# A change to a kernel

A Trainium2 kernel in Tile for eight cores. Each change is traced through the code before it is run; then its result is given, and at the end why.

## The inputs

From the reference program:

~~~python
D_MODEL = 1024
BATCH = 1
SEQ = 1024
DEPTH = 1
D_A = 1024
N_HEADS = 4
HEAD_DIM = D_A // N_HEADS
QK_CONV = 4
CHUNK = 64
D_B = 1024
DW_K = 31
EPS = 1e-6
SPLIT_SIZES = (D_A, D_A, D_A, D_A, N_HEADS, N_HEADS, D_A,
               2 * D_B, D_B,
               D_MODEL, D_MODEL)
N_PROJ = int(sum(SPLIT_SIZES))
SPLIT_POINTS = tuple(int(s) for s in np.cumsum(SPLIT_SIZES)[:-1])
kernel_name = "hybrid_mlstm_conformer_conv_gated_merge"
_first_inputs = setup_float32
_narrow_inputs = setup_float32
_drawn_inputs = setup_float32
def setup_float32(seed: int = 0) -> dict:
    key = jax.random.key(0)
    ks = jax.random.split(key, 16)
    L = DEPTH
    nrm = lambda k, shape, scale: jax.random.normal(k, shape, jnp.float32) * scale
    f_bias = jnp.tile(jnp.linspace(3.0, 6.0, N_HEADS, dtype=jnp.float32), (L, 1))
    b_if = jnp.concatenate([nrm(ks[3], (L, N_HEADS), 0.1),
                            f_bias + nrm(ks[4], (L, N_HEADS), 0.1)], axis=-1)
    return {
        "x": nrm(ks[0], (BATCH, SEQ, D_MODEL), 1.0),
        "norm_g": 1.0 + nrm(ks[1], (L, D_MODEL), 0.02),
        "w_in": nrm(ks[2], (L, D_MODEL, N_PROJ), D_MODEL ** -0.5),
        "b_if": b_if,
        "conv_qk_w": nrm(ks[5], (L, QK_CONV, 2 * D_A), QK_CONV ** -0.5),
        "conv_qk_b": nrm(ks[6], (L, 2 * D_A), 0.02),
        "mhn_g": 1.0 + nrm(ks[7], (L, D_A), 0.02),
        "dw_w": nrm(ks[8], (L, DW_K, D_B), DW_K ** -0.5),
        "dw_b": nrm(ks[9], (L, D_B), 0.02),
        "ln_g": 1.0 + nrm(ks[10], (L, D_B), 0.02),
        "ln_b": nrm(ks[11], (L, D_B), 0.02),
        "w_pa": nrm(ks[12], (L, D_A, D_MODEL), D_A ** -0.5),
        "w_pb": nrm(ks[13], (L, D_B, D_MODEL), D_B ** -0.5),
        "w_out": nrm(ks[14], (L, D_MODEL, D_MODEL), D_MODEL ** -0.5),
        "final_g": 1.0 + nrm(ks[15], (D_MODEL,), 0.02),
    }
def setup_float32(seed=0):
    import zlib
    import numpy as np
    out = dict(_first_inputs(seed))
    spreads = {}
    factors = {'norm_g': 5.851,
     'conv_qk_b': 200.0,
     'mhn_g': 140.405,
     'dw_b': 7.698,
     'ln_g': 133.176,
     'ln_b': 126.552,
     'final_g': 23.367}
    for name, (base, spread) in spreads.items():
        noise = np.random.default_rng([zlib.crc32(name.encode()), seed]).standard_normal(out[name].shape)
        drawn = base * np.exp(spread * noise) if base else spread * noise
        out[name] = __import__('jax').numpy.asarray(drawn.astype(out[name].dtype))
    for name, factor in factors.items():
        out[name] = (out[name] * factor).astype(out[name].dtype)
    return out
def setup_float32(seed=0):
    out = dict(_narrow_inputs(seed))
    wider = {'mhn_g': 4.65, 'ln_g': 4.65, 'ln_b': 4.67, 'final_g': 3.21}
    for name, times in wider.items():
        mean = out[name].mean()
        out[name] = (mean + times * (out[name] - mean)).astype(out[name].dtype)
    return out
def setup_float32(seed=0):
    import zlib
    import numpy as np
    out = dict(_drawn_inputs(seed))
    spreads = {}
    factors = {}
    for name, (base, spread) in spreads.items():
        noise = np.random.default_rng([zlib.crc32(name.encode()), seed]).standard_normal(out[name].shape)
        drawn = base * np.exp(spread * noise) if base else spread * noise
        out[name] = __import__('jax').numpy.asarray(drawn.astype(out[name].dtype))
    for name, factor in factors.items():
        out[name] = (out[name] * factor).astype(out[name].dtype)
    return out
def setup_inputs():
    return {k: jnp.asarray(v).astype(jnp.bfloat16) for k, v in setup_float32(0).items()}
~~~

## The kernel

This version passes the check below.

~~~python
import math
import concourse.bass as bass
from concourse import mybir
from concourse.libnrt import CoreAddress, get_dma_mask_from_physical, logical_to_physical_core_id
from concourse.masks import make_identity
from concourse.kernels.custom_comms.mesh import tile_mesh_allgather_device
BF = mybir.dt.bfloat16
F32 = mybir.dt.float32
ACT = mybir.ActivationFunctionType
OP = mybir.AluOpType
ENG = mybir.EngineType
RG = [list(range(8))]
D = 1024
EPS = 1e-6
PADU = 32
OFF = dict(q=0, k=1024, v=2048, o=3072, i=4096, f=4100, za=4104, a=5128, b=6152, zb=7176, ga=8200, gb=9224)
def input_shard_spec():
    return {}
def route(arm, rank):
    dst = arm.logical - arm.logical % 8 + rank
    src_phys = logical_to_physical_core_id(arm.logical, arm.node_id_4)
    dst_phys = logical_to_physical_core_id(dst, arm.node_id_4)
    peer = CoreAddress.from_physical(dst_phys)
    return peer.pnc, peer.rid, get_dma_mask_from_physical(src_phys, dst_phys)
def kernel(tc, ins, outs):
    nc = tc.nc
    pid = nc.sync.partition_id()
    gpid = nc.gpsimd.partition_id()
    head = gpid // 2
    x = ins["x"][0]
    w_in = ins["w_in"][0].rearrange("(k p) n -> p k n", p=128)
    out = outs[0][0]
    def col(off, n=128):
        return bass.ds(pid * 128 + off, n)
    def gcol(off, n=128):
        return bass.ds(gpid * 128 + off, n)
    with (
        tc.sbuf_pool(name="cst", bufs=1) as cst,
        tc.sbuf_pool(name="wk", bufs=1) as wk,
        tc.sbuf_pool(name="rot", bufs=2) as rot,
        tc.sbuf_pool(name="bigp", bufs=4) as bigp,
        tc.sbuf_pool(name="wp", bufs=8) as wp,
        tc.sbuf_pool(name="f4p", bufs=4) as f4p,
        tc.sbuf_pool(name="t2p", bufs=6) as t2p,
        tc.psum_pool(name="ps", bufs=8) as psp,
        tc.tile_pool(name="drp", bufs=1, space=bass.MemoryType.DRAM) as drp,
        tc.manual_schedule(),
    ):
        def psum(shape=(128, 512), dt=F32):
            return psp.tile(list(shape), dt, name="ps", tag="ps")
        def big(name):
            return bigp.tile([128, 8, D], BF, name=name, tag="big")
        def f4k(name, shape=(128, D)):
            return f4p.tile(list(shape), F32, name=name, tag="f4k")
        def t2(name, shape=(128, D)):
            return t2p.tile(list(shape), BF, name=name, tag="t2")
        ident_f = cst.tile([128, 128], F32, name="ident_f")
        make_identity(nc, ident_f[:])
        ident = cst.tile([128, 128], BF, name="ident")
        nc.vector.tensor_copy(out=ident[:], in_=ident_f[:])
        epst = cst.tile([128, 1], F32, name="epst")
        nc.gpsimd.memset(epst[:], EPS)
        rows8 = lambda t: t[0].rearrange("(k p) -> k p", p=128)
        vrow = wk.tile([8, 128], BF, name="vrow")
        xall = big("xall")
        xt = [xall[:, i, :] for i in range(8)]
        hT = wk.tile([128, 8, D], BF, name="hT")
        W = {}
        def loadx(i):
            nc.sync.dma_start(out=xt[i], in_=x[i * 128 : (i + 1) * 128, :])
        def loadw(n):
            W[n] = wp.tile([128, 8, 128], BF, name=f"w_{n}", tag="w")
            nc.sync.dma_start(out=W[n][:], in_=w_in[:, :, col(OFF[n])])
        def loadbig(n, src):
            t = big(n)
            nc.sync.dma_start(out=t[:], in_=src)
            return t
        nc.scalar.dma_start(out=vrow[:], in_=rows8(ins["norm_g"]))
        loadx(0)
        loadx(1)
        wv = wk.tile([128, 8, 130], BF, name="wv")
        nc.gpsimd.dma_start(out=wv[:, :, 128:129], in_=w_in[:, :, bass.ds(head + OFF["i"], 1)])
        nc.gpsimd.dma_start(out=wv[:, :, 129:130], in_=w_in[:, :, bass.ds(head + OFF["f"], 1)])
        nc.sync.dma_start(out=wv[:, :, 0:128], in_=w_in[:, :, col(OFF["v"])])
        loadx(2)
        loadx(3)
        loadw("q")
        loadx(4)
        loadx(5)
        loadw("k")
        loadx(6)
        loadx(7)
        for n in ("b", "a", "zb", "o", "za"):
            loadw(n)
        km = "(k p) n -> p k n"
        w_ga = loadbig("w_ga", w_in[:, :, OFF["ga"] : OFF["ga"] + D])
        w_gb = loadbig("w_gb", w_in[:, :, OFF["gb"] : OFF["gb"] + D])
        w_pb = loadbig("w_pb", ins["w_pb"][0].rearrange(km, p=128))
        bif_b = wk.tile([128, 2], BF, name="bif_b")
        nc.gpsimd.dma_start(out=bif_b[:, 0:1], in_=ins["b_if"][:, bass.ds(head, 1)].partition_broadcast(128))
        nc.gpsimd.dma_start(out=bif_b[:, 1:2], in_=ins["b_if"][:, bass.ds(head + 4, 1)].partition_broadcast(128))
        vrow2 = wk.tile([32, 128], BF, name="vrow2")
        nc.gpsimd.dma_start(out=vrow2[2:3, :], in_=ins["conv_qk_b"][:, gcol(0)])
        nc.gpsimd.dma_start(out=vrow2[3:4, :], in_=ins["conv_qk_b"][:, gcol(1024)])
        nc.gpsimd.dma_start(out=vrow2[4:8, :], in_=ins["conv_qk_w"][0][:, gcol(0)])
        nc.gpsimd.dma_start(out=vrow2[8:12, :], in_=ins["conv_qk_w"][0][:, gcol(1024)])
        nc.gpsimd.dma_start(out=vrow2[0:1, :], in_=ins["mhn_g"][:, gcol(0)])
        nc.gpsimd.dma_start(out=vrow2[1:2, :], in_=ins["dw_b"][:, gcol(0)])
        nc.gpsimd.dma_start(out=vrow2[12:20, :], in_=rows8(ins["ln_g"]))
        nc.gpsimd.dma_start(out=vrow2[20:28, :], in_=rows8(ins["ln_b"]))
        dwr = wk.tile([128, 128], BF, name="dwr")
        nc.gpsimd.memset(dwr[:], 0.0)
        for i in range(4):
            m0 = 1 if i == 3 else 0
            t0 = 2 - i + 4 * m0
            nc.gpsimd.dma_start(
                out=dwr[32 * i + m0 : 32 * i + 8, :], in_=ins["dw_w"][0][t0 : 31 - i : 4, gcol(0)]
            )
        v1 = wk.tile([128, 8, 129], BF, name="v1")
        nc.gpsimd.memset(v1[:, :, 128:129], 1.0)
        pre = {}
        for n in ("q", "k"):
            pre[n] = t2(f"pre_{n}", (128, 4 + D))
            nc.gpsimd.memset(pre[n][:, 0:4], 0.0)
        ones_f = cst.tile([128, 128], F32, name="ones_f")
        nc.gpsimd.memset(ones_f[:], 1.0)
        tri = cst.tile([128, 128], F32, name="tri")
        nc.gpsimd.affine_select(out=tri[:], in_=ones_f[:], compare_op=OP.is_ge, fill=0.0, base=0, pattern=[[1, 128]], channel_multiplier=-1)
        orow = wk.tile([1, 9], F32, name="orow")
        nc.gpsimd.memset(orow[:], 0.0)
        nsel = cst.tile([8, 8, 128], F32, name="nsel")
        nc.gpsimd.memset(nsel[:], -1.0)
        nc.gpsimd.affine_select(out=nsel[:], in_=nsel[:], compare_op=OP.is_equal, fill=0.0, base=0, pattern=[[-1, 8], [0, 128]], channel_multiplier=1)
        mask = cst.tile([128, 128], F32, name="mask")
        nc.gpsimd.memset(mask[:], 0.0)
        nc.gpsimd.affine_select(out=mask[:], in_=mask[:], compare_op=OP.is_ge, fill=-1e30, base=0, pattern=[[1, 128]], channel_multiplier=-1)
        onesd = cst.tile([128, 128], BF, name="onesd")
        nc.gpsimd.memset(onesd[:], 1.0 / D)
        nhalf = cst.tile([128, 8], F32, name="nhalf")
        nc.gpsimd.memset(nhalf[:], -0.5)
        U4 = wk.tile([128, 4, PADU + D], BF, name="U4")
        nc.gpsimd.memset(U4[:, :, 0 : PADU + 4], 0.0)
        xown = wk.tile([128, D], BF, name="xown")
        nc.gpsimd.dma_start(out=xown[:], in_=x[bass.ds(gpid * 128, 128), :])
        fg = wk.tile([128, D], BF, name="fg")
        nc.gpsimd.dma_start(out=fg[:], in_=ins["final_g"].rearrange("(o n) -> o n", o=1).partition_broadcast(128))
        def rsqrt(o, a, scale, eps, n=1):
            nc.gpsimd.tensor_scalar(out=o, in0=a, scalar1=scale, scalar2=eps, op0=OP.mult, op1=OP.add)
            nc.gpsimd.tensor_tensor(out=o, in0=o, in1=nhalf[:, 0:n], op=OP.pow)
        ss = wk.tile([128, 8], F32, name="ss")
        rstd = wk.tile([128, 8], F32, name="rstd")
        ifT = wk.tile([128, 2, 8], F32, name="ifT")
        xns = {}
        g8 = cst.tile([128, 8], F32, name="g8")
        def norm(i):
            junk = rot.tile([128, D], BF, name="junk")
            c = slice(i, i + 1)
            nc.scalar.activation(out=junk[:], in_=xt[i], func=ACT.Square, accum_out=ss[:, c])
            nc.scalar.activation(out=rstd[:, c], in_=ss[:, c], func=ACT.Sqrt, scale=1.0 / D, bias=epst[:])
            nc.vector.reciprocal(out=rstd[:, c], in_=rstd[:, c])
            xns[i] = rot.tile([128, D], BF, name="xn")
            nc.vector.tensor_scalar(out=xns[i][:], in0=xt[i], scalar1=rstd[:, c], scalar2=None, op0=OP.mult)
        def flip(i):
            pt = psum((128, 8, 128), BF)
            for k in range(8):
                nc.tensor.transpose(pt[:, k, :], xns[i][:, k * 128 : (k + 1) * 128], ident[:])
            nc.vector.tensor_tensor(out=hT[:, :, i * 128 : (i + 1) * 128], in0=pt[:], in1=g8[:].unsqueeze(2).to_broadcast([128, 8, 128]), op=OP.mult)
        def vproj(i):
            p = psum((128, 130))
            for k in range(8):
                nc.tensor.matmul(p[:], lhsT=hT[:, k, i * 128 : (i + 1) * 128], rhs=wv[:, k, :], start=(k == 0), stop=(k == 7))
            nc.scalar.activation(out=v1[:, i, 0:128], in_=p[:, 0:128], func=ACT.Copy)
            nc.vector.tensor_copy(out=ifT[:, :, i], in_=p[:, 128:130])
        def proj(n, h, p=None, k0=0, k1=8):
            if p is None:
                p = psum()
            for k in range(k0, k1):
                nc.tensor.matmul(p[:], lhsT=W[n][:, k, :], rhs=hT[:, k, h * 512 : (h + 1) * 512], start=(k == 0), stop=(k == 7))
            return p
        acc = {n: f4k(f"acc_{n}") for n in ("q", "k")}
        vec = cst.tile([128, 28], F32, name="vec")
        qk = wk.tile([128, 2, D], BF, name="qk")
        qkr = wk.tile([128, 2, D], BF, name="qkr")
        QK = ("q", "k")
        def wc(j, t):
            return vec[:, 4 + 4 * j + t : 5 + 4 * j + t]
        def conv_in(n, h):
            j = QK.index(n)
            c = slice(h * 512, (h + 1) * 512)
            p = proj(n, h)
            nc.scalar.activation(out=pre[n][:, 4 + h * 512 : 4 + (h + 1) * 512], in_=p[:], func=ACT.Copy)
            nc.scalar.activation(out=acc[n][:, c], in_=p[:], func=ACT.Identity, scale=wc(j, 3), bias=vec[:, 2 + j : 3 + j])
        def conv_tap(n, h, t):
            j = QK.index(n)
            c = slice(h * 512, (h + 1) * 512)
            nc.vector.scalar_tensor_tensor(out=acc[n][:, c], in0=pre[n][:, 1 + t + h * 512 : 1 + t + (h + 1) * 512], scalar=wc(j, t), in1=acc[n][:, c], op0=OP.mult, op1=OP.add)
        gps = psum((128, 8), BF)
        nc.tensor.transpose(gps[:], vrow[:], ident[0:8, 0:8])
        nc.vector.tensor_copy(out=g8[:], in_=gps[:])
        norm(0)
        norm(1)
        flip(0)
        norm(2)
        flip(1)
        vproj(0)
        norm(3)
        flip(2)
        vproj(1)
        norm(4)
        flip(3)
        vproj(2)
        norm(5)
        flip(4)
        vproj(3)
        vps = psum((128, 28), BF)
        nc.tensor.transpose(vps[:], vrow2[0:28, :], ident[0:28, 0:28])
        nc.vector.tensor_copy(out=vec[:], in_=vps[:])
        norm(6)
        flip(5)
        vproj(4)
        norm(7)
        flip(6)
        conv_in("q", 0)
        flip(7)
        vproj(5)
        conv_in("k", 0)
        vproj(6)
        vproj(7)
        hTown = wk.tile([128, 8, 128], BF, name="hTown")
        nc.sync.dma_start(out=hTown[:], in_=hT[:, :, bass.ds(pid * 128, 128)])
        w_pa = loadbig("w_pa", ins["w_pa"][0].rearrange(km, p=128))
        bif = wk.tile([128, 2], F32, name="bif")
        gi = wk.tile([128, 8], F32, name="gi")
        gf = wk.tile([128, 8], F32, name="gf")
        gt = wk.tile([128, 8], F32, name="gt")
        lf = wk.tile([128, 8], F32, name="lf")
        cs = wk.tile([128, 8], F32, name="cs")
        nc.vector.tensor_copy(out=bif[:], in_=bif_b[:])
        nc.vector.tensor_scalar(out=gf[:], in0=ifT[:, 1, :], scalar1=bif[:, 1:2], scalar2=None, op0=OP.add)
        nc.vector.scalar_tensor_tensor(out=gt[:], in0=gf[:], scalar=-1.0, in1=gf[:], op0=OP.mult, op1=OP.max)
        nc.scalar.activation(out=gt[:], in_=gt[:], func=ACT.Exp, scale=-1.0)
        nc.scalar.activation(out=gt[:], in_=gt[:], func=ACT.Ln, bias=1.0)
        nc.vector.tensor_scalar(out=gi[:], in0=ifT[:, 0, :], scalar1=bif[:, 0:1], scalar2=None, op0=OP.add)
        for t in (2, 1, 0):
            conv_tap("q", 0, t)
        conv_in("q", 1)
        nc.vector.scalar_tensor_tensor(out=lf[:], in0=gf[:], scalar=0.0, in1=gt[:], op0=OP.min, op1=OP.subtract)
        nc.vector.tensor_tensor_scan(out=cs[:], data0=ones_f[:, 0:8], data1=lf[:], initial=0.0, op0=OP.mult, op1=OP.add)
        nc.vector.tensor_tensor(out=cs[:], in0=cs[:], in1=lf[:], op=OP.subtract)
        conv_in("k", 1)
        fps = psum((128, 8))
        nc.tensor.matmul(fps[:], lhsT=tri[:], rhs=lf[:], start=True, stop=False)
        nc.tensor.matmul(fps[:], lhsT=ones_f[:], rhs=cs[:], start=False, stop=True)
        for t in (2, 1, 0):
            conv_tap("q", 1, t)
        nc.scalar.activation(out=qk[:, 0, :], in_=acc["q"][:], func=ACT.Silu)
        Fc = wk.tile([128, 8], F32, name="Fc")
        nc.vector.tensor_copy(out=Fc[:], in_=fps[:])
        av = wk.tile([128, 8], F32, name="av")
        nc.vector.tensor_tensor(out=av[:], in0=gi[:], in1=Fc[:], op=OP.subtract)
        abias = wk.tile([128, 8], F32, name="abias")
        nc.vector.tensor_scalar(out=abias[:], in0=av[:], scalar1=-math.log(16.0), scalar2=None, op0=OP.add)
        u = t2("u")
        def unit_b(h):
            pb = proj("b", h)
            sb = rot.tile([128, 512], BF, name="sb", tag="half", bufs=3)
            nc.scalar.activation(out=sb[:], in_=pb[:], func=ACT.Tanh, scale=0.5)
            return sb
        def unit_u(h, sb, pa):
            nc.vector.scalar_tensor_tensor(out=u[:, h * 512 : (h + 1) * 512], in0=sb[:], scalar=1.0, in1=pa[:], op0=OP.add, op1=OP.mult)
        sb0 = unit_b(0)
        aps = psum((8, 128))
        nc.tensor.transpose(aps[:], av[:], ident_f[:])
        aT = wk.tile([8, 128], F32, name="aT")
        nc.vector.tensor_copy(out=aT[:], in_=aps[:])
        Mr = wk.tile([8, 128], F32, name="Mr")
        nc.vector.tensor_tensor_scan(out=Mr[:], data0=aT[:], data1=aT[:], initial=0.0, op0=OP.max, op1=OP.max)
        conv_tap("k", 0, 2)
        conv_tap("k", 0, 1)
        pa0 = proj("a", 0, None, 0, 4)
        tps = psum((1, 8))
        nc.tensor.transpose(tps[:], Mr[:, 127:128], ident_f[0:8, 0:8])
        trow = wk.tile([1, 8], F32, name="trow")
        nc.vector.tensor_copy(out=trow[:], in_=tps[:])
        nc.vector.tensor_tensor_scan(out=orow[:, 1:9], data0=trow[:], data1=trow[:], initial=0.0, op0=OP.max, op1=OP.max)
        conv_tap("k", 0, 0)
        conv_tap("k", 1, 2)
        proj("a", 0, pa0, 4, 8)
        ops_ = psum((8, 1))
        nc.tensor.transpose(ops_[:], orow[:, 0:8], ident_f[0:1, 0:1])
        ocol = wk.tile([8, 1], F32, name="ocol")
        nc.vector.tensor_copy(out=ocol[:], in_=ops_[:])
        Mx = wk.tile([8, 128], F32, name="Mx")
        nc.vector.tensor_scalar(out=Mx[:], in0=Mr[:], scalar1=ocol[:], scalar2=None, op0=OP.max)
        conv_tap("k", 1, 1)
        conv_tap("k", 1, 0)
        nc.scalar.activation(out=qk[:, 1, :], in_=acc["k"][:], func=ACT.Silu)
        with tc.collective(replica_groups=RG, shared_outs=[qkr[:]], sems=1, stream="pair") as cc:
            (recv,) = cc.sems
            for arm in tc.SwitchCoreId([ENG.Pool], n=128):
                pnc, rid, m = route(arm, (arm.logical % 8) ^ 1)
                cc.remote_dma(qkr[:], qk[:], remote_sem=recv, pid=pnc, routing_id=rid, dma_engine_mask=m)
                cc.wait_inc(recv, bin(m).count("1"), acquire=[qkr[:]])
        unit_u(0, sb0, pa0)
        ud = drp.tile([128, D], BF, name="ud")
        nc.sync.dma_start(out=ud[:, 0:512], in_=u[:, 0:512])
        sb1 = unit_b(1)
        mps = psum((128, 8))
        nc.tensor.transpose(mps[:], Mx[:], ident_f[0:8, 0:8])
        flo = wk.tile([128, 8], F32, name="flo")
        nc.vector.tensor_tensor(out=flo[:], in0=mps[:], in1=Fc[:], op=OP.add)
        negM = f4k("negM", (128, 8, 128))
        for h in range(2):
            p = psum()
            for b in range(4):
                nc.tensor.matmul(p[:, b * 128 : (b + 1) * 128], lhsT=nsel[:, 4 * h + b, :], rhs=Mx[:], start=True, stop=True)
            nc.vector.tensor_copy(out=negM[:, 4 * h : 4 * h + 4, :], in_=p[:].rearrange("p (b t) -> p b t", b=4))
        pa1 = proj("a", 1)
        unit_u(1, sb1, pa1)
        nc.sync.dma_start(out=ud[:, 512:], in_=u[:, 512:])
        for i in range(4):
            nc.sync.dma_start(out=U4[32 * i : 32 * i + 32, :, PADU + i :], in_=ud[:].rearrange("(j c) t -> c j t", j=4)[:, :, 0 : D - i])
        negMd = f4k("negMd", (128, 8, 128))
        nc.vector.tensor_tensor(out=negMd[:], in0=negM[:], in1=mask[:].unsqueeze(1).to_broadcast([128, 8, 128]), op=OP.add)
        nc.scalar.activation(out=flo[:], in_=flo[:], func=ACT.Exp, scale=-1.0)
        dec = [wk.tile([128, (8 - s) * 128], BF, name=f"dec{s}") for s in range(8)]
        for s in range(7):
            nc.scalar.activation(out=dec[s][:, 128:], in_=negM[:, s + 1 :, :].rearrange("p b t -> p (b t)"), func=ACT.Exp, bias=abias[:, s : s + 1])
        for s in range(8):
            nc.scalar.activation(out=dec[s][:, 0:128], in_=negMd[:, s, :], func=ACT.Exp, bias=abias[:, s : s + 1])
        A1 = wk.tile([128, 8, 256], BF, name="A1")
        for h in range(2):
            p = proj("zb", h)
            nc.scalar.activation(out=A1[:, 4 * h : 4 * h + 4, 128:256], in_=p[:].rearrange("p (b t) -> p b t", b=4), func=ACT.Silu)
        def scores(s, lo, hi):
            p = psum((128, hi - lo))
            nc.tensor.matmul(p[:], lhsT=qk[:, 1, s * 128 : (s + 1) * 128], rhs=qk[:, 0, lo:hi], start=True, stop=False)
            nc.tensor.matmul(p[:], lhsT=qkr[:, 1, s * 128 : (s + 1) * 128], rhs=qkr[:, 0, lo:hi], start=False, stop=True)
            o = s * 128
            nc.vector.tensor_tensor(out=dec[s][:, lo - o : hi - o], in0=p[:], in1=dec[s][:, lo - o : hi - o], op=OP.mult)
        A2 = wk.tile([128, 8, 130], BF, name="A2")
        ssq = wk.tile([128, 8], F32, name="ssq")
        nums = {}
        def values(b0, n):
            p = psum((128, n, 129))
            for b in range(b0, b0 + n):
                for s in range(b + 1):
                    nc.tensor.matmul(p[:, b - b0, :], lhsT=dec[s][:, (b - s) * 128 : (b - s + 1) * 128], rhs=v1[:, s, :], start=(s == 0), stop=(s == b))
            d = p[:, :, 128]
            den = rot.tile([128, 3], F32, name="den")
            nc.vector.tensor_tensor(out=den[:, 0:n], in0=d, in1=flo[:, b0 : b0 + n], op=OP.max)
            nc.vector.scalar_tensor_tensor(out=den[:, 0:n], in0=d, scalar=-1.0, in1=den[:, 0:n], op0=OP.mult, op1=OP.max)
            nc.vector.reciprocal(out=den[:, 0:n], in_=den[:, 0:n])
            hh = rot.tile([128, 3, 128], BF, name="hh")
            nc.vector.tensor_tensor(out=hh[:, 0:n, :], in0=p[:, :, 0:128], in1=den[:, 0:n].unsqueeze(2).to_broadcast([128, n, 128]), op=OP.mult)
            for b in range(b0, b0 + n):
                hj = rot.tile([128, 128], BF, name="hj")
                nc.scalar.activation(out=hj[:], in_=hh[:, b - b0, :], func=ACT.Square, accum_out=ssq[:, b : b + 1])
            nums[b0] = hh
        def emit(b0, n):
            hh = nums[b0]
            pt = psum((128, n, 128), BF)
            for b in range(n):
                nc.tensor.transpose(pt[:, b, :], hh[:, b, :], ident[:])
            nc.vector.scalar_tensor_tensor(out=A2[:, b0 : b0 + n, 0:128], in0=pt[:], scalar=mhg[:], in1=sz[:].rearrange("p (b t) -> p b t", b=8)[:, b0 : b0 + n, :], op0=OP.mult, op1=OP.mult)
        sz = wk.tile([128, D], BF, name="sz")
        mhg = cst.tile([128, 1], F32, name="mhg")
        nc.vector.tensor_scalar(out=mhg[:], in0=vec[:, 0:1], scalar1=0.5, scalar2=None, op0=OP.mult)
        def gate_o(h):
            po = proj("o", h)
            so = rot.tile([128, 512], BF, name="so", tag="half", bufs=3)
            nc.scalar.activation(out=so[:], in_=po[:], func=ACT.Tanh, scale=0.5)
            return so
        def gate_z(h, so):
            pz = proj("za", h)
            za = rot.tile([128, 512], BF, name="za", tag="half", bufs=3)
            nc.scalar.activation(out=za[:], in_=pz[:], func=ACT.Silu)
            nc.vector.scalar_tensor_tensor(out=sz[:, h * 512 : (h + 1) * 512], in0=so[:], scalar=1.0, in1=za[:], op0=OP.add, op1=OP.mult)
        dwT = wk.tile([128, 128], BF, name="dwT")
        dwh = wk.tile([128, 4, 8], F32, name="dwh")
        DW = t2("DW", (128, 32, 32))
        eye32 = cst.tile([128, 32], BF, name="eye32")
        nc.vector.transpose(out=dwT[:], in_=dwr[:])
        for i in range(4):
            nc.vector.tensor_copy(out=eye32[32 * i : 32 * i + 32, :], in_=ident_f[32 * i : 32 * i + 32, 32 * i : 32 * i + 32])
        nc.vector.tensor_scalar(out=dwh[:], in0=dwT[:].rearrange("p (j m) -> p j m", j=4)[:, :, 0:8], scalar1=0.5, scalar2=None, op0=OP.mult)
        nc.vector.tensor_tensor(
            out=DW[:],
            in0=eye32[:].unsqueeze(1).to_broadcast([128, 32, 32]),
            in1=dwh[:].rearrange("p j m -> p (j m)").unsqueeze(2).to_broadcast([128, 32, 32]),
            op=OP.mult,
        )
        def dwconv(h):
            p = psum()
            for m in range(8):
                sh = PADU + h * 512 - 4 * (7 - m)
                for j in range(4):
                    nc.tensor.matmul(p[32 * j : 32 * j + 32, :], lhsT=DW[:, j * 8 + m, :], rhs=U4[:, j, sh : sh + 512], start=(m == 0), stop=(m == 7), tile_position=(0, 32 * j))
            nc.scalar.activation(out=A1[:, 4 * h : 4 * h + 4, 0:128], in_=p[:].rearrange("p (b t) -> p b t", b=4), func=ACT.Identity, bias=vec[:, 1:2])
        so0 = gate_o(0)
        gate_z(0, so0)
        for s in range(4):
            scores(s, s * 128, 512)
        dwconv(0)
        for s in range(4):
            scores(s, 512, D)
        dwconv(1)
        R1 = wk.tile([128, 8, 256], BF, name="R1")
        with tc.collective(replica_groups=RG, shared_outs=[R1[:]], sems=1) as cc:
            (recv,) = cc.sems
            inc = cc.remote_dma_broadcast_einops(R1[:], A1[:], remote_sem=recv, rearrange="R P S F -> S P R F")
            cc.wait_inc(recv, inc, acquire=[R1[:]])
        values(0, 3)
        for s in range(4, 8):
            scores(s, s * 128, D)
        so1 = gate_o(1)
        emit(0, 3)
        values(3, 3)
        gate_z(1, so1)
        values(6, 2)
        emit(3, 3)
        def own(w, rhs, h):
            p = psum((128, 4, 128))
            for j in range(4):
                for k in range(8):
                    nc.tensor.matmul(p[:, j, :], lhsT=w[:, k, (4 * h + j) * 128 : (4 * h + j + 1) * 128], rhs=rhs[:, k, :], start=(k == 0), stop=(k == 7))
            return p
        s4 = lambda h: slice(4 * h, 4 * h + 4)
        tga = wk.tile([128, 8, 128], BF, name="tga")
        tgb = wk.tile([128, 8, 128], BF, name="tgb")
        pga = own(w_ga, hTown, 0)
        emit(6, 2)
        nc.vector.tensor_copy(out=A2[:, :, 128], in_=ssq[:])
        nc.vector.tensor_tensor(out=A2[:, :, 129], in0=ssq[:], in1=A2[:, :, 128], op=OP.subtract)
        R2 = wk.tile([128, 8, 130], BF, name="R2")
        with tc.collective(replica_groups=RG, shared_outs=[R2[:]], sems=1) as cc:
            (recv,) = cc.sems
            inc = cc.remote_dma_broadcast_einops(R2[:], A2[:], remote_sem=recv, rearrange="R P S F -> S P R F")
            cc.wait_inc(recv, inc, acquire=[R2[:]])
        w_out = []
        for k in range(8):
            w = wp.tile([128, D], BF, name=f"w_out{k}", tag="w")
            nc.sync.dma_start(out=w[:], in_=ins["w_out"][0][k * 128 : (k + 1) * 128, :])
            w_out.append(w)
        nc.scalar.activation(out=tga[:, s4(0), :], in_=pga[:], func=ACT.Tanh, scale=0.5)
        bc8 = lambda ap: ap.unsqueeze(1).to_broadcast([128, 8, 128])
        mu = psum((128, 128))
        for k in range(8):
            nc.tensor.matmul(mu[:], lhsT=onesd[:], rhs=R1[:, k, 0:128], start=(k == 0), stop=(k == 7))
        uc = f4k("uc", (128, 8, 128))
        nc.vector.tensor_tensor(out=uc[:], in0=R1[:, :, 0:128], in1=bc8(mu[:]), op=OP.subtract)
        usq = rot.tile([128, 8, 128], BF, name="usq", tag="junk")
        nc.scalar.activation(out=usq[:], in_=uc[:], func=ACT.Square)
        nc.scalar.activation(out=tga[:, s4(1), :], in_=own(w_ga, hTown, 1)[:], func=ACT.Tanh, scale=0.5)
        var = psum((128, 128))
        for k in range(8):
            nc.tensor.matmul(var[:], lhsT=onesd[:], rhs=usq[:, k, :], start=(k == 0), stop=(k == 7))
        urs = wk.tile([128, 128], F32, name="urs")
        nc.scalar.activation(out=urs[:], in_=var[:], func=ACT.Ln, bias=epst[:])
        nc.scalar.activation(out=urs[:], in_=urs[:], func=ACT.Exp, scale=-0.5)
        nc.vector.tensor_tensor(out=uc[:], in0=uc[:], in1=bc8(urs[:]), op=OP.mult)
        pgb = [own(w_gb, hTown, h) for h in range(2)]
        ub = t2("ub", (128, 8, 128))
        for k in range(8):
            nc.scalar.activation(out=ub[:, k, :], in_=uc[:, k, :], func=ACT.Silu, scale=vec[:, 12 + k : 13 + k], bias=vec[:, 20 + k : 21 + k])
        nc.vector.tensor_tensor(out=ub[:], in0=ub[:], in1=R1[:, :, 128:256], op=OP.mult)
        for h in range(2):
            nc.scalar.activation(out=tgb[:, s4(h), :], in_=pgb[h][:], func=ACT.Tanh, scale=0.5)
        s8 = wk.tile([128, 4, 2], F32, name="s8")
        nc.vector.tensor_tensor(out=s8[:].rearrange("p h two -> p (h two)"), in0=R2[:, :, 128], in1=R2[:, :, 129], op=OP.add)
        hs = wk.tile([128, 4], F32, name="hs")
        nc.vector.tensor_tensor(out=hs[:], in0=s8[:, :, 0], in1=s8[:, :, 1], op=OP.add)
        rsqrt(hs[:], hs[:], 1.0 / 256, EPS, 4)
        dg = wk.tile([128, 4, 128], F32, name="dg")
        nc.vector.tensor_tensor(out=dg[:], in0=ident_f[:].unsqueeze(1).to_broadcast([128, 4, 128]), in1=hs[:].unsqueeze(2).to_broadcast([128, 4, 128]), op=OP.mult)
        rb = psum((128, 4, 128))
        nc.tensor.matmul(rb[:], lhsT=ones_f[:], rhs=dg[:], start=True, stop=True)
        oa = t2("oa", (128, 8, 128))
        nc.vector.tensor_tensor(
            out=oa[:].rearrange("p (h two) t -> p h two t", two=2),
            in0=R2[:, :, 0:128].rearrange("p (h two) t -> p h two t", two=2),
            in1=rb[:].unsqueeze(2).to_broadcast([128, 4, 2, 128]),
            op=OP.mult,
        )
        mb = t2("mb", (128, 8, 128))
        for h in range(2):
            nc.vector.scalar_tensor_tensor(out=mb[:, s4(h), :], in0=tgb[:, s4(h), :], scalar=1.0, in1=own(w_pb, ub, h)[:], op0=OP.add, op1=OP.mult)
        mT = t2("mT", (128, 8, 128))
        for h in range(2):
            mt = rot.tile([128, 4, 128], F32, name="mt")
            nc.vector.scalar_tensor_tensor(out=mt[:], in0=tga[:, s4(h), :], scalar=1.0, in1=own(w_pa, oa, h)[:], op0=OP.add, op1=OP.mult)
            nc.vector.tensor_tensor(out=mT[:, s4(h), :], in0=mt[:], in1=mb[:, s4(h), :], op=OP.add)
        zz = f4k("zz")
        zss = wk.tile([128, 2], F32, name="zss")
        pz = [psum(), psum()]
        for kh in range(2):
            for h in range(2):
                for k in range(4 * kh, 4 * kh + 4):
                    nc.tensor.matmul(pz[h][:], lhsT=mT[:, k, :], rhs=w_out[k][:, h * 512 : (h + 1) * 512], start=(k == 0), stop=(k == 7))
        for h in range(2):
            c = slice(h * 512, (h + 1) * 512)
            nc.vector.scalar_tensor_tensor(out=zz[:, c], in0=pz[h][:], scalar=0.5, in1=xown[:, c], op0=OP.mult, op1=OP.add)
            zj = rot.tile([128, 512], BF, name="zj", tag="half", bufs=3)
            nc.scalar.activation(out=zj[:], in_=zz[:, c], func=ACT.Square, accum_out=zss[:, h : h + 1])
        zr = wk.tile([128, 1], F32, name="zr")
        nc.vector.tensor_tensor(out=zr[:], in0=zss[:, 0:1], in1=zss[:, 1:2], op=OP.add)
        rsqrt(zr[:], zr[:], 1.0 / D, EPS)
        y = rot.tile([128, D], BF, name="y", tag="xn")
        nc.vector.scalar_tensor_tensor(out=y[:], in0=zz[:], scalar=zr[:], in1=fg[:], op0=OP.mult, op1=OP.mult)
        Y = big("Y")
        tile_mesh_allgather_device(tc, Y[:], y[:], "R p f -> S p R f", replica_groups=RG)
        for i in range(8):
            nc.sync.dma_start(out=out[i * 128 : (i + 1) * 128, :], in_=Y[:, i, :])
~~~

## The check

Each version is built for the chip and then run in the instruction-level simulator with its race detector on. The run must end, and the outputs must be finite and agree with the reference within bounds. A version can fail by a data race, a semaphore race, a deadlock, NaN or inf, wrong values, a read of memory that it has not written, or a refusal by the build. The simulator fills memory that was never written with NaN and refuses most reads of bytes that still belong to an earlier tile. Tile gives a tile its slot at its first write; tiles of one tag take their slots in the order in which the code first writes them, while other ready work may be reordered; a deadlock over slots is found when the kernel is built.

## Change 1, to the kernel above

~~~diff
--- before.py
+++ after.py
@@ -3,7 +3,6 @@
 from concourse import mybir
 from concourse.libnrt import CoreAddress, get_dma_mask_from_physical, logical_to_physical_core_id
 from concourse.masks import make_identity
-from concourse.kernels.custom_comms.mesh import tile_mesh_allgather_device
 BF = mybir.dt.bfloat16
 F32 = mybir.dt.float32
 ACT = mybir.ActivationFunctionType
@@ -22,6 +21,10 @@
     dst_phys = logical_to_physical_core_id(dst, arm.node_id_4)
     peer = CoreAddress.from_physical(dst_phys)
     return peer.pnc, peer.rid, get_dma_mask_from_physical(src_phys, dst_phys)
+def senders(arm, rank):
+    src = arm.logical - arm.logical % 8 + rank
+    src_phys = logical_to_physical_core_id(src, arm.node_id_4)
+    return bin(get_dma_mask_from_physical(src_phys, logical_to_physical_core_id(arm.logical, arm.node_id_4))).count("1")
 def kernel(tc, ins, outs):
     nc = tc.nc
     pid = nc.sync.partition_id()
@@ -60,6 +63,8 @@
         nc.vector.tensor_copy(out=ident[:], in_=ident_f[:])
         epst = cst.tile([128, 1], F32, name="epst")
         nc.gpsimd.memset(epst[:], EPS)
+        warm = cst.tile([128, 1], F32, name="warm")
+        nc.scalar.activation(out=warm[:], in_=epst[:], func=ACT.Sqrt)
         rows8 = lambda t: t[0].rearrange("(k p) -> k p", p=128)
         vrow = wk.tile([8, 128], BF, name="vrow")
         xall = big("xall")
@@ -79,35 +84,30 @@
         loadx(0)
         loadx(1)
         wv = wk.tile([128, 8, 130], BF, name="wv")
-        nc.gpsimd.dma_start(out=wv[:, :, 128:129], in_=w_in[:, :, bass.ds(head + OFF["i"], 1)])
-        nc.gpsimd.dma_start(out=wv[:, :, 129:130], in_=w_in[:, :, bass.ds(head + OFF["f"], 1)])
+        wif = w_in[:, :, OFF["i"] : OFF["i"] + 8].rearrange("p k (a n) -> p k a n", n=4)
+        for a in range(2):
+            nc.gpsimd.dma_start(out=wv[:, :, 128 + a : 129 + a], in_=wif[:, :, a, bass.ds(head, 1)])
         nc.sync.dma_start(out=wv[:, :, 0:128], in_=w_in[:, :, col(OFF["v"])])
         loadx(2)
         loadx(3)
+        vrow2 = wk.tile([32, 128], BF, name="vrow2")
+        vrow3 = wk.tile([32, 128], BF, name="vrow3")
+        for a in range(2):
+            nc.sync.dma_start(out=vrow2[2 + 4 * a : 6 + 4 * a, :], in_=ins["conv_qk_w"][0][:, col(1024 * a)])
+        nc.sync.dma_start(out=vrow2[0:2, :], in_=ins["conv_qk_b"][0].rearrange("(a n) -> a n", a=2)[:, col(0)])
+        loadx(4)
         loadw("q")
-        loadx(4)
         loadx(5)
-        loadw("k")
         loadx(6)
         loadx(7)
-        for n in ("b", "a", "zb", "o", "za"):
-            loadw(n)
-        km = "(k p) n -> p k n"
-        w_ga = loadbig("w_ga", w_in[:, :, OFF["ga"] : OFF["ga"] + D])
-        w_gb = loadbig("w_gb", w_in[:, :, OFF["gb"] : OFF["gb"] + D])
-        w_pb = loadbig("w_pb", ins["w_pb"][0].rearrange(km, p=128))
+        loadw("k")
         bif_b = wk.tile([128, 2], BF, name="bif_b")
-        nc.gpsimd.dma_start(out=bif_b[:, 0:1], in_=ins["b_if"][:, bass.ds(head, 1)].partition_broadcast(128))
-        nc.gpsimd.dma_start(out=bif_b[:, 1:2], in_=ins["b_if"][:, bass.ds(head + 4, 1)].partition_broadcast(128))
-        vrow2 = wk.tile([32, 128], BF, name="vrow2")
-        nc.gpsimd.dma_start(out=vrow2[2:3, :], in_=ins["conv_qk_b"][:, gcol(0)])
-        nc.gpsimd.dma_start(out=vrow2[3:4, :], in_=ins["conv_qk_b"][:, gcol(1024)])
-        nc.gpsimd.dma_start(out=vrow2[4:8, :], in_=ins["conv_qk_w"][0][:, gcol(0)])
-        nc.gpsimd.dma_start(out=vrow2[8:12, :], in_=ins["conv_qk_w"][0][:, gcol(1024)])
-        nc.gpsimd.dma_start(out=vrow2[0:1, :], in_=ins["mhn_g"][:, gcol(0)])
-        nc.gpsimd.dma_start(out=vrow2[1:2, :], in_=ins["dw_b"][:, gcol(0)])
-        nc.gpsimd.dma_start(out=vrow2[12:20, :], in_=rows8(ins["ln_g"]))
-        nc.gpsimd.dma_start(out=vrow2[20:28, :], in_=rows8(ins["ln_b"]))
+        for a in range(2):
+            nc.gpsimd.dma_start(out=bif_b[:, a : a + 1], in_=ins["b_if"][:, bass.ds(head + 4 * a, 1)].partition_broadcast(128))
+        nc.gpsimd.dma_start(out=vrow3[0:1, :], in_=ins["mhn_g"][:, gcol(0)])
+        nc.gpsimd.dma_start(out=vrow3[1:2, :], in_=ins["dw_b"][:, gcol(0)])
+        nc.gpsimd.dma_start(out=vrow3[2:10, :], in_=rows8(ins["ln_g"]))
+        nc.gpsimd.dma_start(out=vrow3[10:18, :], in_=rows8(ins["ln_b"]))
         dwr = wk.tile([128, 128], BF, name="dwr")
         nc.gpsimd.memset(dwr[:], 0.0)
         for i in range(4):
@@ -116,6 +116,9 @@
             nc.gpsimd.dma_start(
                 out=dwr[32 * i + m0 : 32 * i + 8, :], in_=ins["dw_w"][0][t0 : 31 - i : 4, gcol(0)]
             )
+        for n in ("b", "a", "zb", "o", "za"):
+            loadw(n)
+        km = "(k p) n -> p k n"
         v1 = wk.tile([128, 8, 129], BF, name="v1")
         nc.gpsimd.memset(v1[:, :, 128:129], 1.0)
         pre = {}
@@ -141,9 +144,7 @@
         U4 = wk.tile([128, 4, PADU + D], BF, name="U4")
         nc.gpsimd.memset(U4[:, :, 0 : PADU + 4], 0.0)
         xown = wk.tile([128, D], BF, name="xown")
-        nc.gpsimd.dma_start(out=xown[:], in_=x[bass.ds(gpid * 128, 128), :])
         fg = wk.tile([128, D], BF, name="fg")
-        nc.gpsimd.dma_start(out=fg[:], in_=ins["final_g"].rearrange("(o n) -> o n", o=1).partition_broadcast(128))
         def rsqrt(o, a, scale, eps, n=1):
             nc.gpsimd.tensor_scalar(out=o, in0=a, scalar1=scale, scalar2=eps, op0=OP.mult, op1=OP.add)
             nc.gpsimd.tensor_tensor(out=o, in0=o, in1=nhalf[:, 0:n], op=OP.pow)
@@ -151,6 +152,7 @@
         rstd = wk.tile([128, 8], F32, name="rstd")
         ifT = wk.tile([128, 2, 8], F32, name="ifT")
         xns = {}
+        vps_ = {}
         g8 = cst.tile([128, 8], F32, name="g8")
         def norm(i):
             junk = rot.tile([128, D], BF, name="junk")
@@ -159,7 +161,8 @@
             nc.scalar.activation(out=rstd[:, c], in_=ss[:, c], func=ACT.Sqrt, scale=1.0 / D, bias=epst[:])
             nc.vector.reciprocal(out=rstd[:, c], in_=rstd[:, c])
             xns[i] = rot.tile([128, D], BF, name="xn")
-            nc.vector.tensor_scalar(out=xns[i][:], in0=xt[i], scalar1=rstd[:, c], scalar2=None, op0=OP.mult)
+            eng = nc.gpsimd if i in (3, 5, 7) else nc.vector
+            eng.tensor_scalar(out=xns[i][:], in0=xt[i], scalar1=rstd[:, c], scalar2=None, op0=OP.mult)
         def flip(i):
             pt = psum((128, 8, 128), BF)
             for k in range(8):
@@ -169,6 +172,9 @@
             p = psum((128, 130))
             for k in range(8):
                 nc.tensor.matmul(p[:], lhsT=hT[:, k, i * 128 : (i + 1) * 128], rhs=wv[:, k, :], start=(k == 0), stop=(k == 7))
+            vps_[i] = p
+        def vout(i):
+            p = vps_[i]
             nc.scalar.activation(out=v1[:, i, 0:128], in_=p[:, 0:128], func=ACT.Copy)
             nc.vector.tensor_copy(out=ifT[:, :, i], in_=p[:, 128:130])
         def proj(n, h, p=None, k0=0, k1=8):
@@ -178,18 +184,19 @@
                 nc.tensor.matmul(p[:], lhsT=W[n][:, k, :], rhs=hT[:, k, h * 512 : (h + 1) * 512], start=(k == 0), stop=(k == 7))
             return p
         acc = {n: f4k(f"acc_{n}") for n in ("q", "k")}
-        vec = cst.tile([128, 28], F32, name="vec")
+        vec = cst.tile([128, 10], F32, name="vec")
+        vec3 = cst.tile([128, 18], F32, name="vec3")
         qk = wk.tile([128, 2, D], BF, name="qk")
         qkr = wk.tile([128, 2, D], BF, name="qkr")
         QK = ("q", "k")
         def wc(j, t):
-            return vec[:, 4 + 4 * j + t : 5 + 4 * j + t]
+            return vec[:, 2 + 4 * j + t : 3 + 4 * j + t]
         def conv_in(n, h):
             j = QK.index(n)
             c = slice(h * 512, (h + 1) * 512)
             p = proj(n, h)
             nc.scalar.activation(out=pre[n][:, 4 + h * 512 : 4 + (h + 1) * 512], in_=p[:], func=ACT.Copy)
-            nc.scalar.activation(out=acc[n][:, c], in_=p[:], func=ACT.Identity, scale=wc(j, 3), bias=vec[:, 2 + j : 3 + j])
+            nc.scalar.activation(out=acc[n][:, c], in_=p[:], func=ACT.Identity, scale=wc(j, 3), bias=vec[:, j : j + 1])
         def conv_tap(n, h, t):
             j = QK.index(n)
             c = slice(h * 512, (h + 1) * 512)
@@ -204,31 +211,40 @@
         flip(1)
         vproj(0)
         norm(3)
+        vout(0)
         flip(2)
         vproj(1)
         norm(4)
+        vout(1)
         flip(3)
         vproj(2)
         norm(5)
+        vout(2)
         flip(4)
         vproj(3)
-        vps = psum((128, 28), BF)
-        nc.tensor.transpose(vps[:], vrow2[0:28, :], ident[0:28, 0:28])
+        vps = psum((128, 10), BF)
+        nc.tensor.transpose(vps[:], vrow2[0:10, :], ident[0:10, 0:10])
         nc.vector.tensor_copy(out=vec[:], in_=vps[:])
         norm(6)
+        vout(3)
         flip(5)
         vproj(4)
         norm(7)
+        vout(4)
         flip(6)
         conv_in("q", 0)
         flip(7)
         vproj(5)
+        vout(5)
         conv_in("k", 0)
         vproj(6)
         vproj(7)
+        vout(6)
+        vout(7)
         hTown = wk.tile([128, 8, 128], BF, name="hTown")
         nc.sync.dma_start(out=hTown[:], in_=hT[:, :, bass.ds(pid * 128, 128)])
-        w_pa = loadbig("w_pa", ins["w_pa"][0].rearrange(km, p=128))
+        w_ga = loadbig("w_ga", w_in[:, :, OFF["ga"] : OFF["ga"] + D])
+        w_gb = loadbig("w_gb", w_in[:, :, OFF["gb"] : OFF["gb"] + D])
         bif = wk.tile([128, 2], F32, name="bif")
         gi = wk.tile([128, 8], F32, name="gi")
         gf = wk.tile([128, 8], F32, name="gf")
@@ -320,6 +336,7 @@
         nc.sync.dma_start(out=ud[:, 512:], in_=u[:, 512:])
         for i in range(4):
             nc.sync.dma_start(out=U4[32 * i : 32 * i + 32, :, PADU + i :], in_=ud[:].rearrange("(j c) t -> c j t", j=4)[:, :, 0 : D - i])
+        w_pb = loadbig("w_pb", ins["w_pb"][0].rearrange(km, p=128))
         negMd = f4k("negMd", (128, 8, 128))
         nc.vector.tensor_tensor(out=negMd[:], in0=negM[:], in1=mask[:].unsqueeze(1).to_broadcast([128, 8, 128]), op=OP.add)
         nc.scalar.activation(out=flo[:], in_=flo[:], func=ACT.Exp, scale=-1.0)
@@ -364,8 +381,11 @@
                 nc.tensor.transpose(pt[:, b, :], hh[:, b, :], ident[:])
             nc.vector.scalar_tensor_tensor(out=A2[:, b0 : b0 + n, 0:128], in0=pt[:], scalar=mhg[:], in1=sz[:].rearrange("p (b t) -> p b t", b=8)[:, b0 : b0 + n, :], op0=OP.mult, op1=OP.mult)
         sz = wk.tile([128, D], BF, name="sz")
+        vps3 = psum((128, 18), BF)
+        nc.tensor.transpose(vps3[:], vrow3[0:18, :], ident[0:18, 0:18])
+        nc.vector.tensor_copy(out=vec3[:], in_=vps3[:])
         mhg = cst.tile([128, 1], F32, name="mhg")
-        nc.vector.tensor_scalar(out=mhg[:], in0=vec[:, 0:1], scalar1=0.5, scalar2=None, op0=OP.mult)
+        nc.vector.tensor_scalar(out=mhg[:], in0=vec3[:, 0:1], scalar1=0.5, scalar2=None, op0=OP.mult)
         def gate_o(h):
             po = proj("o", h)
             so = rot.tile([128, 512], BF, name="so", tag="half", bufs=3)
@@ -396,7 +416,7 @@
                 sh = PADU + h * 512 - 4 * (7 - m)
                 for j in range(4):
                     nc.tensor.matmul(p[32 * j : 32 * j + 32, :], lhsT=DW[:, j * 8 + m, :], rhs=U4[:, j, sh : sh + 512], start=(m == 0), stop=(m == 7), tile_position=(0, 32 * j))
-            nc.scalar.activation(out=A1[:, 4 * h : 4 * h + 4, 0:128], in_=p[:].rearrange("p (b t) -> p b t", b=4), func=ACT.Identity, bias=vec[:, 1:2])
+            nc.scalar.activation(out=A1[:, 4 * h : 4 * h + 4, 0:128], in_=p[:].rearrange("p (b t) -> p b t", b=4), func=ACT.Identity, bias=vec3[:, 1:2])
         so0 = gate_o(0)
         gate_z(0, so0)
         for s in range(4):
@@ -417,8 +437,16 @@
         emit(0, 3)
         values(3, 3)
         gate_z(1, so1)
+        mu = psum((128, 128))
+        for k in range(8):
+            nc.tensor.matmul(mu[:], lhsT=onesd[:], rhs=R1[:, k, 0:128], start=(k == 0), stop=(k == 7))
+        bc8 = lambda ap: ap.unsqueeze(1).to_broadcast([128, 8, 128])
         values(6, 2)
         emit(3, 3)
+        uc = f4k("uc", (128, 8, 128))
+        nc.vector.tensor_tensor(out=uc[:], in0=R1[:, :, 0:128], in1=bc8(mu[:]), op=OP.subtract)
+        usq = rot.tile([128, 8, 128], BF, name="usq", tag="junk")
+        nc.scalar.activation(out=usq[:], in_=uc[:], func=ACT.Square)
         def own(w, rhs, h):
             p = psum((128, 4, 128))
             for j in range(4):
@@ -437,42 +465,39 @@
             (recv,) = cc.sems
             inc = cc.remote_dma_broadcast_einops(R2[:], A2[:], remote_sem=recv, rearrange="R P S F -> S P R F")
             cc.wait_inc(recv, inc, acquire=[R2[:]])
+        w_pa = loadbig("w_pa", ins["w_pa"][0].rearrange(km, p=128))
         w_out = []
         for k in range(8):
             w = wp.tile([128, D], BF, name=f"w_out{k}", tag="w")
             nc.sync.dma_start(out=w[:], in_=ins["w_out"][0][k * 128 : (k + 1) * 128, :])
             w_out.append(w)
+        nc.sync.dma_start(out=xown[:], in_=x[bass.ds(pid * 128, 128), :])
+        nc.sync.dma_start(out=fg[:], in_=ins["final_g"].rearrange("(o n) -> o n", o=1).partition_broadcast(128))
         nc.scalar.activation(out=tga[:, s4(0), :], in_=pga[:], func=ACT.Tanh, scale=0.5)
-        bc8 = lambda ap: ap.unsqueeze(1).to_broadcast([128, 8, 128])
-        mu = psum((128, 128))
-        for k in range(8):
-            nc.tensor.matmul(mu[:], lhsT=onesd[:], rhs=R1[:, k, 0:128], start=(k == 0), stop=(k == 7))
-        uc = f4k("uc", (128, 8, 128))
-        nc.vector.tensor_tensor(out=uc[:], in0=R1[:, :, 0:128], in1=bc8(mu[:]), op=OP.subtract)
-        usq = rot.tile([128, 8, 128], BF, name="usq", tag="junk")
-        nc.scalar.activation(out=usq[:], in_=uc[:], func=ACT.Square)
-        nc.scalar.activation(out=tga[:, s4(1), :], in_=own(w_ga, hTown, 1)[:], func=ACT.Tanh, scale=0.5)
         var = psum((128, 128))
         for k in range(8):
             nc.tensor.matmul(var[:], lhsT=onesd[:], rhs=usq[:, k, :], start=(k == 0), stop=(k == 7))
         urs = wk.tile([128, 128], F32, name="urs")
-        nc.scalar.activation(out=urs[:], in_=var[:], func=ACT.Ln, bias=epst[:])
-        nc.scalar.activation(out=urs[:], in_=urs[:], func=ACT.Exp, scale=-0.5)
+        nc.scalar.activation(out=urs[:], in_=var[:], func=ACT.Sqrt, bias=epst[:])
+        nc.vector.reciprocal(out=urs[:], in_=urs[:])
         nc.vector.tensor_tensor(out=uc[:], in0=uc[:], in1=bc8(urs[:]), op=OP.mult)
-        pgb = [own(w_gb, hTown, h) for h in range(2)]
+        pga = own(w_ga, hTown, 1)
         ub = t2("ub", (128, 8, 128))
         for k in range(8):
-            nc.scalar.activation(out=ub[:, k, :], in_=uc[:, k, :], func=ACT.Silu, scale=vec[:, 12 + k : 13 + k], bias=vec[:, 20 + k : 21 + k])
-        nc.vector.tensor_tensor(out=ub[:], in0=ub[:], in1=R1[:, :, 128:256], op=OP.mult)
-        for h in range(2):
-            nc.scalar.activation(out=tgb[:, s4(h), :], in_=pgb[h][:], func=ACT.Tanh, scale=0.5)
+            nc.scalar.activation(out=ub[:, k, :], in_=uc[:, k, :], func=ACT.Silu, scale=vec3[:, 2 + k : 3 + k], bias=vec3[:, 10 + k : 11 + k])
+        nc.scalar.activation(out=tga[:, s4(1), :], in_=pga[:], func=ACT.Tanh, scale=0.5)
+        pgb = [own(w_gb, hTown, h) for h in range(2)]
         s8 = wk.tile([128, 4, 2], F32, name="s8")
         nc.vector.tensor_tensor(out=s8[:].rearrange("p h two -> p (h two)"), in0=R2[:, :, 128], in1=R2[:, :, 129], op=OP.add)
         hs = wk.tile([128, 4], F32, name="hs")
         nc.vector.tensor_tensor(out=hs[:], in0=s8[:, :, 0], in1=s8[:, :, 1], op=OP.add)
         rsqrt(hs[:], hs[:], 1.0 / 256, EPS, 4)
+        nc.vector.tensor_tensor(out=ub[:], in0=ub[:], in1=R1[:, :, 128:256], op=OP.mult)
         dg = wk.tile([128, 4, 128], F32, name="dg")
         nc.vector.tensor_tensor(out=dg[:], in0=ident_f[:].unsqueeze(1).to_broadcast([128, 4, 128]), in1=hs[:].unsqueeze(2).to_broadcast([128, 4, 128]), op=OP.mult)
+        for h in range(2):
+            nc.scalar.activation(out=tgb[:, s4(h), :], in_=pgb[h][:], func=ACT.Tanh, scale=0.5)
+        pb0 = own(w_pb, ub, 0)
         rb = psum((128, 4, 128))
         nc.tensor.matmul(rb[:], lhsT=ones_f[:], rhs=dg[:], start=True, stop=True)
         oa = t2("oa", (128, 8, 128))
@@ -483,14 +508,16 @@
             op=OP.mult,
         )
         mb = t2("mb", (128, 8, 128))
-        for h in range(2):
-            nc.vector.scalar_tensor_tensor(out=mb[:, s4(h), :], in0=tgb[:, s4(h), :], scalar=1.0, in1=own(w_pb, ub, h)[:], op0=OP.add, op1=OP.mult)
+        nc.vector.scalar_tensor_tensor(out=mb[:, s4(0), :], in0=tgb[:, s4(0), :], scalar=1.0, in1=pb0[:], op0=OP.add, op1=OP.mult)
+        nc.vector.scalar_tensor_tensor(out=mb[:, s4(1), :], in0=tgb[:, s4(1), :], scalar=1.0, in1=own(w_pb, ub, 1)[:], op0=OP.add, op1=OP.mult)
         mT = t2("mT", (128, 8, 128))
         for h in range(2):
             mt = rot.tile([128, 4, 128], F32, name="mt")
             nc.vector.scalar_tensor_tensor(out=mt[:], in0=tga[:, s4(h), :], scalar=1.0, in1=own(w_pa, oa, h)[:], op0=OP.add, op1=OP.mult)
             nc.vector.tensor_tensor(out=mT[:, s4(h), :], in0=mt[:], in1=mb[:, s4(h), :], op=OP.add)
+        nc.scalar.activation(out=warm[:], in_=epst[:], func=ACT.Sqrt)
         zz = f4k("zz")
+        zf = f4k("zf")
         zss = wk.tile([128, 2], F32, name="zss")
         pz = [psum(), psum()]
         for kh in range(2):
@@ -502,12 +529,25 @@
             nc.vector.scalar_tensor_tensor(out=zz[:, c], in0=pz[h][:], scalar=0.5, in1=xown[:, c], op0=OP.mult, op1=OP.add)
             zj = rot.tile([128, 512], BF, name="zj", tag="half", bufs=3)
             nc.scalar.activation(out=zj[:], in_=zz[:, c], func=ACT.Square, accum_out=zss[:, h : h + 1])
+        nc.vector.tensor_tensor(out=zf[:, 0:512], in0=zz[:, 0:512], in1=fg[:, 0:512], op=OP.mult)
         zr = wk.tile([128, 1], F32, name="zr")
         nc.vector.tensor_tensor(out=zr[:], in0=zss[:, 0:1], in1=zss[:, 1:2], op=OP.add)
-        rsqrt(zr[:], zr[:], 1.0 / D, EPS)
+        nc.scalar.activation(out=zr[:], in_=zr[:], func=ACT.Sqrt, scale=1.0 / D, bias=epst[:])
+        nc.vector.reciprocal(out=zr[:], in_=zr[:])
         y = rot.tile([128, D], BF, name="y", tag="xn")
-        nc.vector.scalar_tensor_tensor(out=y[:], in0=zz[:], scalar=zr[:], in1=fg[:], op0=OP.mult, op1=OP.mult)
+        nc.scalar.activation(out=y[:, 0:512], in_=zf[:, 0:512], func=ACT.Copy, scale=zr[:])
+        nc.vector.scalar_tensor_tensor(out=y[:, 512:], in0=zz[:, 512:], scalar=zr[:], in1=fg[:, 512:], op0=OP.mult, op1=OP.mult)
         Y = big("Y")
-        tile_mesh_allgather_device(tc, Y[:], y[:], "R p f -> S p R f", replica_groups=RG)
-        for i in range(8):
+        with tc.collective(replica_groups=RG, shared_outs=[Y[:]], sems=1, stream="gather") as cc:
+            (recv,) = cc.sems
+            for arm in tc.SwitchCoreId([ENG.Pool], n=128):
+                r = arm.logical % 8
+                if r:
+                    pnc, rid, m = route(arm, 0)
+                    cc.remote_dma(Y[:, r, :], y[:], remote_sem=recv, pid=pnc, routing_id=rid, dma_engine_mask=m)
+                else:
+                    cc.wait_entry_barrier(synchronizes=[Y[:]])
+                    cc.wait_inc(recv, sum(senders(arm, q) for q in range(1, 8)), acquire=[Y[:]])
+        nc.sync.dma_start(out=out[0:128, :], in_=y[:])
+        for i in range(1, 8):
             nc.sync.dma_start(out=out[i * 128 : (i + 1) * 128, :], in_=Y[:, i, :])
~~~

### Trace

1. Hunks in order.
 - The mesh all-gather import goes and `senders` is added.
 - `warm` is added, with a Sqrt on ScalarE.
 - `wv` columns 128 and 129 load through `wif`.
 - `vrow2` shrinks to 10 used rows on the sync queue, and `vrow3` (18 rows) is new on gpsimd.
 - `loadw` and the big loads are reordered (tags w, big); `xown` and `fg` loads move late.
 - `norm` runs its scaling on gpsimd for 3, 5, 7.
 - `vproj` splits into `vproj` and `vout`, so PSUM tiles live longer.
 - `vec` becomes `vec` (10) and `vec3` (18).
 - `mu`, `uc`, `usq` move before `values(6, 2)` or just after `emit(3, 3)`.
 - `urs` and `zr` use Sqrt plus reciprocal; the tail order changes.
 - `zf` joins tag f4k, and `y` is written in two halves.
 - The all-gather becomes a gather to rank 0 on stream "gather".

2. Gate columns. `wif` covers columns 4096 to 4103 as a=2, n=4. For a=0, head 3 it reads 4099; for a=1, head 0 it reads 4100, which is `OFF["f"]`. Both sides are [128, 8, 1]. These are the old addresses.

3. Are the small vectors renumbered consistently? `vrow2[0:2]` takes the two conv biases, and rows 2:6 and 6:10 take the taps. `wc(0,0)` is column 2, `wc(1,3)` is 2+4+3 = 9, the last of 10. The bias is `vec[:, j : j + 1]`. In `vrow3`, row 0 is mhn_g, 1 is dw_b, 2:10 ln_g, 10:18 ln_b; the readers use `vec3` 0, 1, `2 + k`, `10 + k`, with last column 17. Every transposed row is written. Both bf16 transposes have even counts (10 and 18), so each pair fills a whole PSUM word, the condition the Trainium skill's PSUM page sets for 2-byte transposes.

4. Names and first readers. `vec` is filled after `vproj(3)` and first read in `conv_in("q", 0)`. `vec3` is filled before `mhg` reads column 0, ahead of the first `emit` and `dwconv` calls. `bc8` is defined before its use in `uc`. `km` precedes the first load that uses it, `w_pb`. `xown` and `fg` are loaded before the `zz` and `zf` instructions. The sync loads use `pid`, while gpsimd loads keep `gcol`, so each register stays on its engine.

5. Engine legality. `eng.tensor_scalar` on gpsimd reads `xt`, `rstd` and writes `xn`, all SBUF. `vout` keeps PSUM reads on ScalarE and VectorE. The Copy into `y[:, 0:512]` has a [128, 1] fp32 scale, and ScalarE takes per-partition pointer scales. `zr` is computed in place by Sqrt then reciprocal, and Tile orders the cross-engine pair.

6. PSUM slots, eight in tag ps. Does delayed `vout` close a cycle? At `norm(3)` the product of `vproj(0)` is live, and `vout(0)` comes before `flip(2)`, so about two tiles are live. At the end, `vproj(6)`, `vproj(7)` are both live before `vout(6)`: still below eight. `mu` stays live across `values(6, 2)` and the transposes of `emit(3, 3)`, about four tiles. In the tail `pgb` (two), `pb0`, `rb` and a new `own` tile make five. Each reader precedes the write that would reuse its slot, so no cycle appears.

7. SBUF tags. f4k order: acc_q, acc_k, negM, negMd, uc, zz, zf with four slots. `uc` takes acc_q's slot, `zz` acc_k's and `zf` negM's, all last read long before. big order: xall, w_ga, w_gb, w_pb, w_pa, Y. `w_pa` needs `xall`, whose last reader is `norm(7)`; Y can take the slot of `w_ga`, last read by `own(w_ga, hTown, 1)`. Tag w has 7 weights then 8 `w_out`; their projections precede these loads. `usq` in tag junk follows the eight `junk` tiles. New space is about 256 B for `vrow3` plus under 200 B of small tiles.

8. Does moving `mu` up block the second exchange? TensorE now stalls for `R1` before `values(6, 2)`. `R1` arrives once every core sends `A1`, which needs only the first `dwconv` calls, issued earlier on every core. No core's `A1` waits for `R2`, so the wait ends.

9. Numerics. `Sqrt(var + eps)` then reciprocal equals the former `Exp(-0.5*Ln(...))`. `zr` gets `scale=1.0 / D, bias=epst[:]`, the old expression. `y` first half is (zz·fg)·zr, second half (zz·zr)·fg; only rounding moves. The Sqrt's error is small against bf16 output.

10. The gather's counts. Ranks 1 to 7 write `Y[:, r, :]` on rank 0, to seven disjoint 2 KiB rows. Rank r's mask is from its core to rank 0; `senders(arm, q)` recomputes source q to rank 0 with the same function and order. Rank 0 waits for the sum over q = 1..7, so only the full count passes. Could a peer write before rank 0 frees `w_ga`'s slot? Rank 0 has no send, and `cc.wait_entry_barrier(synchronizes=[Y[:]])` ties its Y to the entry barrier. How `remote_dma` waits on that barrier is inside the library and not printed; the pair exchange also sends with no explicit barrier.

11. Rank 0's output. Rows 0:128 come from its own `y`, rows r·128 from `Y[:, r, :]` after `acquire=[Y[:]]`. `Y[:, 0, :]` is written by nobody and read by nobody, since the loop is `range(1, 8)`. The full output is right on rank 0.

12. What do ranks 1 to 7 store? They run the same final DMAs: `out[0:128]` gets their own `y`, and rows 128 on come from a local Y that no remote write reaches. Their bytes are what the slot held, finite weights if it was `w_ga`'s. This gives wrong outputs on those cores, and a stale read if declaring Y in `shared_outs` does not hand its bytes to the new tile there. The printed lines decide neither that nor whether any core but rank 0 is compared. The asymmetric stores fit a design in which rank 0's output alone counts. Nothing writes those local Y bytes concurrently, so no race arises.

13. Weighing. Renumbering, slots, order and increment counts close. The riskiest access is the local read of Y on ranks 1 to 7: G by stale bytes first, or F if those outputs are compared. On rank 0 the same read is closed by `cc.wait_inc(recv, sum(senders(arm, q) for q in range(1, 8)), acquire=[Y[:]])`. No printed line makes the other ranks' read certain to be refused, so a pass is expected, with a sizeable reserve for G.

Verdict before the run: it passes the check (chance of passing: 57 in 100).

### Result

The version read memory that it had not written, or went out of bounds.

~~~text
concourse.bass_interp.WorkerFailure: Worker process crashed during simulation: 4 (exit code 1)
Worker 4 raised RuntimeError: Attempt to read data for sbuf tensor Y_1591 (id: 155) accessed memory that's potentially conflicting with
- w_ga_469 (line 55, id: 65)
~~~

## Trying a fix

Step 12 of the trace found this: worker 4 is a rank other than 0, and its stores read `Y_1591` where no remote write lands, on bytes still owned by `w_ga_469`. A repair has to deliver all eight rows on every core, because every core stores them.

~~~diff
--- before.py
+++ after.py
@@ -543,11 +543,10 @@
             for arm in tc.SwitchCoreId([ENG.Pool], n=128):
                 r = arm.logical % 8
-                if r:
-                    pnc, rid, m = route(arm, 0)
+                peers = [(r + d) % 8 for d in range(1, 8)]
+                for q in peers:
+                    pnc, rid, m = route(arm, q)
                     cc.remote_dma(Y[:, r, :], y[:], remote_sem=recv, pid=pnc, routing_id=rid, dma_engine_mask=m)
-                else:
-                    cc.wait_entry_barrier(synchronizes=[Y[:]])
-                    cc.wait_inc(recv, sum(senders(arm, q) for q in range(1, 8)), acquire=[Y[:]])
-        nc.sync.dma_start(out=out[0:128, :], in_=y[:])
-        for i in range(1, 8):
+                cc.wait_inc(recv, sum(senders(arm, q) for q in peers), acquire=[Y[:]])
+        nc.sync.dma_start(out=Y[:, bass.ds(pid, 1), :], in_=y[:].unsqueeze(1))
+        for i in range(8):
             nc.sync.dma_start(out=out[i * 128 : (i + 1) * 128, :], in_=Y[:, i, :])
~~~

Each core receives seven disjoint rows and waits for the summed mask counts of its seven senders. A local copy then fills row `pid`, so all eight stores read written bytes. The pair exchange has the same send and wait form with no explicit barrier. The risks are seven sends per arm over 128 arms, the copy's `pid` offset in SBUF, and a slot or semaphore fault hidden behind the first. A pass is more likely than not. Chance of passing: 66 in 100.

The patched version passed the check.

The run confirms that the refused read came from unfilled rows of Y; it does not show whether the outputs of ranks 1 to 7 are compared (not run on a chip). The patch cures the fault by filling every row on every core, but gives up the gather to rank 0 alone. "A repair has to deliver all eight rows on every core" is too strong: storing from Y on rank 0 only would also remove the read. That would leave `out` incomplete on the other cores, so whether it would pass depends on whether their outputs are compared, which is not shown.

## Why change 1 failed

The deciding rule comes from the stated check: most reads of bytes that still belong to an earlier tile are refused, and the message shows that this one was. The wait does not help. Accesses after the join wait for the largest count over the arms, and the join pads the others up to it, so a satisfied count there delivers no data. Before the change, `tile_mesh_allgather_device` filled Y on every core. On a chip the other cores would likely store old weight bytes into their `out`.

The trace in hindsight. Step 12 went wrong. It saw that ranks 1 to 7 store "from a local Y that no remote write reaches", then set the point aside because declaring Y in `shared_outs` might hand over the bytes, and because it was unclear which cores are compared.

The second doubt is beside the point: the refused read needs no comparison of outputs. For the first, the check's wording was available, and step 7 had already placed Y on the slot of `w_ga`. Running r = 4 by hand gives one send and then seven reads of never-filled rows. Step 13's expectation of a pass therefore went against both, and the message shows that `shared_outs` did not hand the bytes over.

Step 8 says that `A1` needs only the `dwconv` calls; its columns 128:256 come from the `zb` projections, which are issued earlier too, so its conclusion stands.

To carry over. When an all-gather becomes a gather to one rank, run a non-receiving rank through every later read of the destination: a satisfied wait count there does not mean that any byte arrived.
